# Earlier schedule for the last group's transposes and output projection (ScalarE, VectorE, TensorE)

A Trainium2 kernel in raw Bass, reviewed for correctness before it was run.

## The reference

~~~python
import jax
import jax.numpy as jnp
from jax import lax
import numpy as np
D_MODEL = 1024
BATCH = 1
SEQ = 256
DEPTH = 2
CHUNK = 64
N_MIXERS = 2
RMS_EPS = 1e-6
SWA_WINDOW = 128
SWA_CHUNKS = SWA_WINDOW // CHUNK
A_HEADS = 16
A_KV_HEADS = 4
A_GROUP = A_HEADS // A_KV_HEADS
A_HEAD_DIM = 64
A_Q_DIM = A_HEADS * A_HEAD_DIM
A_KV_DIM = A_KV_HEADS * A_HEAD_DIM
A_QKV_DIM = A_Q_DIM + 2 * A_KV_DIM
B_QK_HEADS = 8
B_V_HEADS = 16
B_HEAD_DIM = 128
B_QK_DIM = B_QK_HEADS * B_HEAD_DIM
B_V_DIM = B_V_HEADS * B_HEAD_DIM
B_CONV_DIM = 2 * B_QK_DIM + B_V_DIM
B_IN_DIM = B_CONV_DIM + B_V_DIM + 2 * B_V_HEADS
CONV_WIDTH = 4
D_FF_DENSE = 2816
N_EXPERTS = 8
TOP_K = 2
D_FF_EXPERT = 3584
kernel_name = 'hybrid_swa_sink_gdn_moe_trunk'
def rmsnorm(x, g):
    xf = x.astype(jnp.float32)
    y = xf * lax.rsqrt(jnp.mean(xf * xf, axis=-1, keepdims=True) + RMS_EPS)
    return (y * g.astype(jnp.float32)).astype(x.dtype)
def l2norm(x):
    return x * lax.rsqrt(jnp.sum(x * x, axis=-1, keepdims=True) + RMS_EPS)
def alibi_slopes():
    return jnp.exp2(-8.0 * jnp.arange(1, A_HEADS + 1, dtype=jnp.float32) / A_HEADS)
def chunk_band(t, nc):
    pad = [(0, 0)] * t.ndim
    parts = []
    for back in range(SWA_CHUNKS - 1, -1, -1):
        pad[1] = (back, 0)
        parts.append(jnp.pad(t, pad)[:, :nc])
    return jnp.concatenate(parts, axis=2)
def swa_sink_attention(h, w_qkv, b_qkv, sinks, w_o):
    bsz, seq, _ = h.shape
    nc = seq // CHUNK
    kb_len = SWA_CHUNKS * CHUNK
    qkv = h @ w_qkv + b_qkv
    q, k, v = jnp.split(qkv, [A_Q_DIM, A_Q_DIM + A_KV_DIM], axis=-1)
    q = q.reshape(bsz, nc, CHUNK, A_KV_HEADS, A_GROUP, A_HEAD_DIM)
    k = k.reshape(bsz, nc, CHUNK, A_KV_HEADS, A_HEAD_DIM)
    v = v.reshape(bsz, nc, CHUNK, A_KV_HEADS, A_HEAD_DIM)
    k_band = chunk_band(k, nc)
    v_band = chunk_band(v, nc)
    scores = jnp.einsum('bnqhgd,bnkhd->bhgnqk', q, k_band).astype(jnp.float32) * (A_HEAD_DIM ** -0.5)
    qi = jnp.arange(CHUNK)[:, None]
    kj = jnp.arange(kb_len)[None, :]
    dist = jnp.abs(qi + (SWA_CHUNKS - 1) * CHUNK - kj).astype(jnp.float32)
    slopes = alibi_slopes().reshape(A_KV_HEADS, A_GROUP, 1, 1, 1)
    scores = scores - slopes * dist
    key_chunk = jnp.arange(nc)[:, None] + kj // CHUNK - (SWA_CHUNKS - 1)
    valid = (key_chunk >= 0)[:, None, :]
    scores = jnp.where(valid, scores, -jnp.inf)
    sink = sinks.astype(jnp.float32).reshape(A_KV_HEADS, A_GROUP, 1, 1, 1)
    m = jnp.maximum(jnp.max(scores, axis=-1, keepdims=True), sink)
    p = jnp.exp(scores - m)
    probs = p / (jnp.sum(p, axis=-1, keepdims=True) + jnp.exp(sink - m))
    out = jnp.einsum('bhgnqk,bnkhd->bnqhgd', probs.astype(v.dtype), v_band)
    return out.reshape(bsz, seq, A_Q_DIM) @ w_o
def causal_depthwise_conv(x, w):
    k_w, ch = w.shape
    return lax.conv_general_dilated(x, w[:, None, :], window_strides=(1,), padding=[(k_w - 1, 0)],
                                    dimension_numbers=('NWC', 'WIO', 'NWC'), feature_group_count=ch)
def chunk_gated_delta_rule(q, k, v, beta, g):
    bsz, seq, nh, dk = q.shape
    dv = v.shape[-1]
    nc = seq // CHUNK
    def to_chunks(t):
        return t.reshape(bsz, nc, CHUNK, nh, -1).transpose(0, 3, 1, 2, 4)
    q, k, v = to_chunks(q), to_chunks(k), to_chunks(v)
    beta = beta.reshape(bsz, nc, CHUNK, nh).transpose(0, 3, 1, 2)
    gc = jnp.cumsum(g.reshape(bsz, nc, CHUNK, nh).transpose(0, 3, 1, 2), axis=-1)
    causal = jnp.tril(jnp.ones((CHUNK, CHUNK), dtype=bool))
    strict = jnp.tril(jnp.ones((CHUNK, CHUNK), dtype=bool), k=-1)
    decay = jnp.exp(jnp.where(causal, gc[..., :, None] - gc[..., None, :], -jnp.inf))
    k_beta = k * beta[..., None]
    a_low = jnp.where(strict, jnp.einsum('bhnid,bhnjd->bhnij', k_beta, k) * decay, 0.0)
    eye = jnp.eye(CHUNK, dtype=q.dtype)
    t_inv = lax.linalg.triangular_solve(eye + a_low, jnp.broadcast_to(eye, a_low.shape),
                                        left_side=True, lower=True, unit_diagonal=True)
    u = t_inv @ (v * beta[..., None])
    w = t_inv @ (k_beta * jnp.exp(gc)[..., None])
    attn_intra = jnp.einsum('bhnid,bhnjd->bhnij', q, k) * decay
    q_dec = q * jnp.exp(gc)[..., None]
    g_last = gc[..., -1]
    k_tail = k * jnp.exp(g_last[..., None] - gc)[..., None]
    def step(state, inp):
        q_n, u_n, w_n, a_n, kt_n, gl_n = inp
        v_new = u_n - w_n @ state
        o_n = q_n @ state + a_n @ v_new
        state = state * jnp.exp(gl_n)[..., None, None] + jnp.swapaxes(kt_n, -1, -2) @ v_new
        return state, o_n
    xs = tuple(jnp.moveaxis(t, 2, 0) for t in (q_dec, u, w, attn_intra, k_tail, g_last))
    state0 = jnp.zeros((bsz, nh, dk, dv), dtype=q.dtype)
    _, o = lax.scan(step, state0, xs)
    return o.transpose(1, 0, 3, 2, 4).reshape(bsz, seq, nh, dv)
def gated_deltanet(h, w_in, conv_w, a_log, dt_bias, norm_g, w_o):
    bsz, seq, _ = h.shape
    proj = h @ w_in
    qkv, z, b, a = jnp.split(proj, [B_CONV_DIM, B_CONV_DIM + B_V_DIM, B_CONV_DIM + B_V_DIM + B_V_HEADS], axis=-1)
    qkv = jax.nn.silu(causal_depthwise_conv(qkv, conv_w)).astype(jnp.float32)
    q, k, v = jnp.split(qkv, [B_QK_DIM, 2 * B_QK_DIM], axis=-1)
    rep = B_V_HEADS // B_QK_HEADS
    q = jnp.repeat(l2norm(q.reshape(bsz, seq, B_QK_HEADS, B_HEAD_DIM)) * (B_HEAD_DIM ** -0.5), rep, axis=2)
    k = jnp.repeat(l2norm(k.reshape(bsz, seq, B_QK_HEADS, B_HEAD_DIM)), rep, axis=2)
    v = v.reshape(bsz, seq, B_V_HEADS, B_HEAD_DIM)
    beta = jax.nn.sigmoid(b.astype(jnp.float32))
    g = -jnp.exp(a_log.astype(jnp.float32)) * jax.nn.softplus(a.astype(jnp.float32) + dt_bias.astype(jnp.float32))
    o = chunk_gated_delta_rule(q, k, v, beta, g)
    o = o * lax.rsqrt(jnp.mean(o * o, axis=-1, keepdims=True) + RMS_EPS) * norm_g.astype(jnp.float32)
    o = o * jax.nn.silu(z.astype(jnp.float32).reshape(bsz, seq, B_V_HEADS, B_HEAD_DIM))
    return o.reshape(bsz, seq, B_V_DIM).astype(h.dtype) @ w_o
def swiglu(h, w_gate, w_up, w_down):
    return (jax.nn.silu(h @ w_gate) * (h @ w_up)) @ w_down
def moe_swiglu(h, w_router, w_gate, w_up, w_down):
    bsz, seq, dm = h.shape
    t = h.reshape(-1, dm)
    logits = (t @ w_router).astype(jnp.float32)
    top_v, top_i = lax.top_k(logits, TOP_K)
    gates = jax.nn.softmax(top_v, axis=-1)
    comb = jnp.sum(jax.nn.one_hot(top_i, N_EXPERTS, dtype=jnp.float32) * gates[..., None], axis=1)
    comb = comb.astype(t.dtype)
    out = jnp.zeros_like(t)
    for e in range(N_EXPERTS):
        out = out + comb[:, e:e + 1] * swiglu(t, w_gate[e], w_up[e], w_down[e])
    return out.reshape(bsz, seq, dm)
def setup_inputs(seed: int = 0) -> dict:
    key = jax.random.key(seed)
    ks = jax.random.split(key, 24)
    n_a = (DEPTH + 1) // 2
    n_b = DEPTH // 2
    f32 = jnp.float32
    def w(k, shape, fan_in):
        return jax.random.normal(k, shape, f32) * (fan_in ** -0.5)
    dt = jnp.exp(jax.random.uniform(ks[9], (n_b, B_V_HEADS), f32, np.log(1e-3), np.log(1e-1)))
    return {
        'x': jax.random.normal(ks[0], (BATCH, SEQ, D_MODEL), f32),
        'norm_g': 1.0 + 0.02 * jax.random.normal(ks[1], (DEPTH, 2, D_MODEL), f32),
        'final_norm_g': 1.0 + 0.02 * jax.random.normal(ks[2], (D_MODEL,), f32),
        'attn_w_qkv': w(ks[3], (n_a, D_MODEL, A_QKV_DIM), D_MODEL),
        'attn_b_qkv': 0.02 * jax.random.normal(ks[4], (n_a, A_QKV_DIM), f32),
        'attn_sinks': 0.5 * jax.random.normal(ks[5], (n_a, A_HEADS), f32),
        'attn_w_o': w(ks[6], (n_a, A_Q_DIM, D_MODEL), A_Q_DIM),
        'dn_w_in': w(ks[7], (n_b, D_MODEL, B_IN_DIM), D_MODEL),
        'dn_conv_w': w(ks[8], (n_b, CONV_WIDTH, B_CONV_DIM), CONV_WIDTH),
        'dn_a_log': jnp.log(jax.random.uniform(ks[10], (n_b, B_V_HEADS), f32, 1.0, 16.0)),
        'dn_dt_bias': dt + jnp.log(-jnp.expm1(-dt)),
        'dn_norm_g': 1.0 + 0.02 * jax.random.normal(ks[11], (n_b, B_HEAD_DIM), f32),
        'dn_w_o': w(ks[12], (n_b, B_V_DIM, D_MODEL), B_V_DIM),
        'ffn_w_gate': w(ks[13], (n_a, D_MODEL, D_FF_DENSE), D_MODEL),
        'ffn_w_up': w(ks[14], (n_a, D_MODEL, D_FF_DENSE), D_MODEL),
        'ffn_w_down': w(ks[15], (n_a, D_FF_DENSE, D_MODEL), D_FF_DENSE),
        'moe_w_router': w(ks[16], (n_b, D_MODEL, N_EXPERTS), D_MODEL),
        'moe_w_gate': w(ks[17], (n_b, N_EXPERTS, D_MODEL, D_FF_EXPERT), D_MODEL),
        'moe_w_up': w(ks[18], (n_b, N_EXPERTS, D_MODEL, D_FF_EXPERT), D_MODEL),
        'moe_w_down': w(ks[19], (n_b, N_EXPERTS, D_FF_EXPERT, D_MODEL), D_FF_EXPERT),
    }
def reference(x, norm_g, final_norm_g, attn_w_qkv, attn_b_qkv, attn_sinks, attn_w_o,
              dn_w_in, dn_conv_w, dn_a_log, dn_dt_bias, dn_norm_g, dn_w_o,
              ffn_w_gate, ffn_w_up, ffn_w_down,
              moe_w_router, moe_w_gate, moe_w_up, moe_w_down):
    for i in range(DEPTH):
        j = i // N_MIXERS
        h = rmsnorm(x, norm_g[i, 0])
        if i % N_MIXERS == 0:
            x = x + swa_sink_attention(h, attn_w_qkv[j], attn_b_qkv[j], attn_sinks[j], attn_w_o[j])
        else:
            x = x + gated_deltanet(h, dn_w_in[j], dn_conv_w[j], dn_a_log[j], dn_dt_bias[j], dn_norm_g[j], dn_w_o[j])
        h = rmsnorm(x, norm_g[i, 1])
        f = i // 2
        if i % 2 == 0:
            x = x + swiglu(h, ffn_w_gate[f], ffn_w_up[f], ffn_w_down[f])
        else:
            x = x + moe_swiglu(h, moe_w_router[f], moe_w_gate[f], moe_w_up[f], moe_w_down[f])
    return rmsnorm(x, final_norm_g)
_drawn_inputs = setup_inputs
def setup_inputs(seed=0):
    import zlib
    import numpy as np
    out = dict(_drawn_inputs(seed))
    spreads = {}
    factors = {}
    for name, (base, spread) in spreads.items():
        noise = np.random.default_rng([zlib.crc32(name.encode()), seed]).standard_normal(out[name].shape)
        drawn = base * np.exp(spread * noise) if base else spread * noise
        out[name] = jnp.asarray(drawn.astype(out[name].dtype))
    for name, factor in factors.items():
        out[name] = (out[name] * factor).astype(out[name].dtype)
    return out
~~~

## The kernel before

This version passed the check below.

Parts that the change does not touch are left out, as marked.

~~~python
from contextlib import ExitStack
import numpy as np
import concourse.bass as bass
from concourse import mybir
ALU = mybir.AluOpType
ACT = mybir.ActivationFunctionType
F32 = mybir.dt.float32
F32R = mybir.dt.float32r
I32 = mybir.dt.int32
U32 = mybir.dt.uint32
AX_X = mybir.AxisListType.X
P = 128
SEQ = 256
TB = SEQ // P
D = 1024
KT = D // P
EPS = 1e-6
CHUNK = 64
NCH = SEQ // CHUNK
HEADS, KV_HEADS, HD = 16, 4, 64
QKV = (HEADS + 2 * KV_HEADS) * HD
PAIRS = HEADS // 2
DFF = 2816
QK_DIM, V_DIM, BH = 1024, 2048, 128
VH = 16
GROUPS = 4
GH = VH // GROUPS
IN_DIM = 2 * QK_DIM + 2 * V_DIM + 2 * VH
NE = 8
FFE = 3584
ECH = FFE // 512
BIG = 1e30
PANEL = 2048
RAW, SPLIT = 6, 3
TABLE = {}
# ... lines 36 to 66 left out
def trunk(nc, x, norm_g, final_norm_g, w_qkv, b_qkv, sinks, w_o, w_in, conv_w, a_log, dt_bias, dn_norm_g,
          dn_w_o, f_gate, f_up, f_down, w_router, e_gate, e_up, e_down, tab, ali, out):
    sems = {}
    psum = [nc.alloc_psum_tensor(f"bank{n}", [P, 512], F32) for n in range(8)]
    bank = [b[:, :] for b in psum]
    base = (nc.sbuf_base + 63) // 64 * 64
    KB = 1024
# ... lines 74 to 80 left out
    X = at("X", TB * D, 112)[:, :].rearrange("p (b d) -> p b d", b=TB)
    tabs = at("tabs", 16 * P, 120)
    par = at("par", 964, 128)
    S = at("S", GH * BH, 131.875)[:, :].rearrange("p (h d) -> p h d", h=GH)
# ... lines 85 to 109 left out
    A = eight("A", 56)
# ... lines 111 to 157 left out
    with ExitStack() as ctx:
        def sem(name):
            if name not in sems:
                sems[name] = ctx.enter_context(nc.semaphore(name))
# ... lines 162 to 177 left out
        P_WO = len(panels)
        for c in range(4):
            rows(w_o, c * 256)
        P_FFN = len(panels)
        FCH = DFF // 256
# ... lines 183 to 188 left out
        P_IN = len(panels)
# ... lines 190 to 194 left out
        P_DNO = len(panels)
# ... lines 196 to 200 left out
            rows(dn_w_o, c * 256)
        P_MOE = len(panels)
        EP = 6 * ECH
        assert EP % RAW == 0 and EP % SPLIT == 0
        def slot(t, n, ring):
            return t[:, (n % ring) * PANEL:(n % ring + 1) * PANEL]
        class Split:
            def __init__(self, one):
                self.one, self.n = one, 0
            def upto(self, n):
                while self.n <= min(n, P_MOE - 1):
                    self.one(self.n, self.n)
                    self.n += 1
        def chunk_panel(sp, it, c, i, src):
            sp.wait_ge(lo_ready, it * EP + c * 6 + (P_MOE + 10 - 12 + i - RAW + 1))
            n = P_MOE + 10 + i
            sp.dma_start(slot(raw, n, RAW).rearrange("p (k n) -> p k n", k=src.shape[1] // P),
                         src.rearrange("a (k p) n -> p (a k) n", p=P)).then_inc(landed[n % RAW], 16)
        SPLIT_AFTER = (3, 4, 5, 6, 6, 7)
        SPLIT_AFTER_LAST = (2, 2, 3, 3, 4, 4)
        def conv_src(t):
            return bank[(4, 5, 2, 3)[t // 2]][:, t % 2 * SEQ:(t % 2 + 1) * SEQ]
        def tap(g, t, w):
            tile = (2 * g + t) if t < 2 else (8 + 2 * g + t - 2) if t < 4 else (16 + 4 * g + t - 4)
            return convw_v[:, w, tile:tile + 1]
        def group_part(g):
            return oall[:, :, g * 512:(g + 1) * 512]
        block = ctx.enter_context(nc.Block())
        @block.sync
        def _(sp):
            sp.dma_start(X, x[0].rearrange("(b p) d -> p b d", p=P)).then_inc(x_loaded, 16)
            sp.dma_start(tabs[:, :], tab).then_inc(tab_loaded, 16)
            sp.dma_start(grow[:, :], norm_g.rearrange("l n (k p) -> (l n k) p", p=P)).then_inc(sem("rows_loaded"), 16)
            sp.dma_start(cwrow[:, :], conv_w[0].rearrange("w (t c) -> (w t) c", c=P)).then_inc(sem("rows_loaded"), 16)
            def panel(n, src, free):
                if free is not None:
                    sp.wait_ge(lo_ready, free)
                k = src.shape[1]
                sp.dma_start(slot(raw, n, RAW).rearrange("p (k n) -> p k n", k=k), src).then_inc(landed[n % RAW], 16)
            def upto(n0, n1):
                for n in range(n0, n1):
                    panel(n, panels[n][0], n - RAW + 1 if n >= RAW else None)
            upto(0, 2)
            sp.dma_start(bqkv[:, :], b_qkv.partition_broadcast(P)[:, 0]).then_inc(loads, 16)
# ... lines 245 to 306 left out
        def _(pool):
# ... lines 308 to 326 left out
            for g in range(GROUPS):
# ... lines 328 to 337 left out
                pool.wait_ge(sem("A_ready"), g + 1)
                for lv in range(1, 6):
                    o = off0 if lv % 2 else off1
                    if lv >= 3:
                        pool.wait_ge(sem("P_psum"), (g * 5 + lv - 2) * 2)
                    m_ = tb_(f"level{lv}").unsqueeze(1).broadcast_to([P, 8, P])
                    pool.tensor_tensor(o, A, m_, ALU.mult).then_inc(sem("off_ready"), 1)
                pool.wait_ge(sem("z_ready"), g + 1)
# ... lines 346 to 357 left out
        def _(act):
# ... lines 359 to 387 left out
            for f in range(10):
                act.wait_ge(sem("head_psum"), f + 1)
                if f < 2:
                    src = bank[f % 4][0:HD, :].rearrange("p (h t) -> p h t", h=2)
                    dst = kT[:, 2 * f:2 * f + 2, CHUNK:]
                else:
                    src = bank[f % 4][0:HD, :].rearrange("p (h n q) -> p h n q", h=2, n=NCH)
                    dst = qT[:, :, 2 * f - 4:2 * f - 2, :].rearrange("p n h q -> p h n q")
# ... lines 396 to 427 left out
            for c in range(FCH + 1):
                if c < FCH:
                    up = P_FFN + (3 * c if c else 1)
                    hi_panels.upto(up + 2)
                    act.wait_ge(panel_used, up + 1)
                    for b in range(TB):
                        i = act.activation(sil[:, b * 256:b * 256 + 256], bank[b][:, 0:256], ACT.Silu, scale=rs[:, b:b + 1])
                    i.then_inc(sem("sil_ready"), 1)
                    hi_panels.upto(up + (3 if c else 2))
                    act.wait_ge(sem("hidT_psum"), c + 1)
                    act.copy(hhi[:, :], bank[2]).then_inc(sem("hhi_ready"), 1)
# ... lines 439 to 461 left out
            def projected(g, part):
# ... lines 463 to 465 left out
                for b in range(TB):
                    if part < 2:
                        i = act.activation((group_part(g), prj_v)[part][:, b, :], bank[6 + b], ACT.Copy, scale=rs[:, b:b + 1])
                    else:
                        i = act.activation(group_part(g)[:, b, :], bank[6 + b], ACT.Silu, scale=rs[:, b:b + 1])
                i.then_inc(sem(("prj_qk_ready", "prj_v_ready", "z_ready")[part]), 1)
            def early_hi(j):
                act.wait_ge(sem("on_psum"), j + 1)
                act.copy(xhi[:, j * 512:(j + 1) * 512], bank[6 + j % 2]).then_inc(sem("onhi_ready"), 1)
            for part in range(2):
                hi_panels.upto(P_IN + 2 * part + 3)
                projected(0, part)
                hi_panels.upto(P_IN + 2 * part + 4)
                if part == 0:
                    gate_sums()
            for g in range(GROUPS):
                nxt = P_IN + 6 * (g + 1)
                more = g + 1 < GROUPS
                for t in range(8):
                    if t % 4 == 0:
                        act.wait_ge(sem("ch_psum"), 2 * g + t // 4 + 1)
                    act.activation(cvall[:, t, :], conv_src(t), ACT.Copy, scale=tap(g, t, 3)).then_inc(sem("tap_ready"), 1)
                projected(g, 2)
                hi_panels.upto(nxt + 2)
                act.wait_ge(sem("conv_ready"), 2 * g + 1)
                act.activation(cvall[:, 0:4, :], cvall[:, 0:4, :], ACT.Silu).then_inc(sem("convs_ready"), 1)
                act.wait_ge(sem("back_psum"), 2 * g + 1)
                for n in range(8):
                    i = act.activation(qkT[:, n, :], bank[4 + n // 4][:, n % 4 * P:(n % 4 + 1) * P], ACT.Square,
                                       accum_out=ss8[:, n:n + 1])
                i.then_inc(sem("sq_ready"), 1)
                for b in range(TB):
                    i = act.copy(qk[:, 4 * b:4 * b + 4, :], four(4 + b))
                i.then_inc(sem("qk_ready"), 1)
                act.wait_ge(sem("conv_ready"), 2 * g + 2)
                act.activation(cvall[:, 4:8, :], cvall[:, 4:8, :], ACT.Silu).then_inc(sem("convs_ready"), 1)
                if more:
                    projected(g + 1, 0)
                else:
                    early_hi(0)
                    early_hi(1)
                act.wait_ge(sem("dec_ready"), g + 1)
                act.activation(dA, dA, ACT.Exp, scale=-1.0)
                act.activation(dT, dT, ACT.Exp).then_inc(sem("decay_ready"), 1)
                act.wait_ge(sem("qkT_psum"), g + 1)
                for b in range(TB):
                    i = act.copy(qkT[:, 4 * b:4 * b + 4, :], four(b))
                i.then_inc(sem("qkT_ready"), 1)
                act.wait_ge(sem("qdT_psum"), g + 1)
                for b in range(TB):
                    i = act.copy(qdecT[:, 4 * b:4 * b + 4, :], four(4 + b))
                i.then_inc(sem("qdT_ready"), 1)
                for b in range(TB):
                    act.wait_ge(sem("TT0_psum"), 2 * g + b + 1)
                    act.copy(TT[:, 4 * b:4 * b + 4, :], four(b)).then_inc(sem("TT0_ready"), 1)
                if more:
                    hi_panels.upto(nxt + SPLIT_AFTER[0])
                else:
                    early_hi(2)
                    early_hi(3)
                for lv in range(1, 6):
                    u = g * 5 + lv - 1
                    for b in range(TB):
                        act.wait_ge(sem("P_psum"), 2 * u + b + 1)
                        act.copy(Pm[:, 4 * b:4 * b + 4, :], four(2 + b)).then_inc(sem("P_ready"), 1)
                    if lv < 5:
                        v_ = g * 4 + lv - 1
                        for b in range(TB):
                            act.wait_ge(sem("T_psum"), 2 * v_ + b + 1)
                            act.copy(T[:, 4 * b:4 * b + 4, :], four(b)).then_inc(sem("T_ready"), 1)
                    if more and lv == 2:
                        projected(g + 1, 1)
                    hi_panels.upto(nxt + (SPLIT_AFTER if more else SPLIT_AFTER_LAST)[lv])
                act.wait_ge(sem("wT_psum"), g + 1)
                for b in range(TB):
                    i = act.copy(wT[:, 4 * b:4 * b + 4, :], four(4 + b))
                i.then_inc(sem("wT_ready"), 1)
                for n in range(NCH):
                    r0 = n % 2 * CHUNK
# ... lines 545 to 547 left out
                    if n % 2:
# ... lines 549 to 555 left out
                        i.then_inc(sem("sq_ready"), 1)
                        hi_panels.upto(nxt + (7 if more else 5) + b)
            act.wait_ge(panel_used, P_DNO + 4)
            for f in range(4, 8):
# ... lines 560 to 628 left out
        def _(dve):
# ... lines 630 to 688 left out
            def largest(n):
# ... lines 690 to 693 left out
                for h in range(2):
                    i = dve.scalar_tensor_tensor(out=sc[:, m, h * 512:(h + 1) * 512], in0=bank[4 + 2 * m + h],
                                                 scalar=HD ** -0.5, in1=abias[:, 1 if n else 0, h * 512:(h + 1) * 512],
                                                 op0=ALU.mult, op1=ALU.add)
                link(i)
# ... lines 699 to 728 left out
            for c in range(FCH + 1):
                if c < FCH:
                    up = P_FFN + (3 * c if c else 1)
                    lo_panels.upto(up + 2)
                    dve.wait_ge(sem("sil_ready"), c + 1)
# ... lines 734 to 737 left out
                    i.then_inc(sem("hid_ready"), 1)
                    lo_panels.upto(up + (3 if c else 2))
                    dve.wait_ge(sem("hhi_ready"), c + 1)
                    dve.tensor_tensor(hlo[:, :], bank[2], hhi[:, :].bitcast(F32), ALU.subtract)\
# ... lines 742 to 766 left out
            lo_panels.upto(P_IN + 4)
            def early_lo(j):
                dve.wait_ge(sem("onhi_ready"), j + 1)
                s_ = slice(j * 512, (j + 1) * 512)
# ... lines 771 to 782 left out
            for g in range(GROUPS):
# ... lines 784 to 788 left out
                        for t in range(4 * half, 4 * half + 4):
                            if w == 2:
                                dve.wait_ge(sem("tap_ready"), 8 * g + t // 2 * 2 + 2)
                            i = dve.scalar_tensor_tensor(out=cvall[:, t, s_:], in0=conv_src(t)[:, 0:SEQ - s_],
                                                         scalar=tap(g, t, w), in1=cvall[:, t, s_:], op0=ALU.mult, op1=ALU.add)
                        if w:
                            link(i)
                    i.then_inc(sem("conv_ready"), 1)
                lo_panels.upto(nxt + 2)
                dve.wait_ge(sem("R_psum"), g + 1)
                for n in range(8):
                    b, h = divmod(n, GH)
                    col = gc[:, b * VH + g * GH + h:b * VH + g * GH + h + 1]
                    r_ = bank[b][:, h * P:(h + 1) * P]
                    dve.scalar_tensor_tensor(out=dA[:, n, :], in0=r_, scalar=col, in1=tb_("off_strict"),
                                             op0=ALU.subtract, op1=ALU.add)
                    i = dve.scalar_tensor_tensor(out=dT[:, n, :], in0=r_, scalar=col, in1=tb_("off_upper"),
                                                 op0=ALU.subtract, op1=ALU.subtract)
                i.then_inc(sem("dec_ready"), 1)
                dve.wait_ge(sem("back_psum"), 2 * g + 2)
                for b in range(TB):
                    be = beta[:, b * VH + g * GH:b * VH + g * GH + GH].unsqueeze(2).broadcast_to([P, GH, P])
                    i = dve.tensor_tensor(vb[:, 4 * b:4 * b + 4, :], bank[2 + b].rearrange("p (n f) -> p n f", n=4), be, ALU.mult)
                i.then_inc(sem("vb_ready"), 1)
                dve.wait_ge(sem("qk_ready"), g + 1)
                dve.wait_ge(sem("rs_ready"), 3 + 3 * g + 1)
                r3 = r8.rearrange("p (b n) -> p b n", b=TB)
                link(dve.tensor_scalar(r3[:, :, 0:2], r3[:, :, 0:2], BH ** -0.5, None, ALU.mult))
                dve.tensor_tensor(qk, qk, r8.unsqueeze(2).broadcast_to([P, 8, P]), ALU.mult).then_inc(sem("qkn_ready"), 1)
                if not more:
                    early_lo(0)
                    early_lo(1)
                dve.wait_ge(sem("decay_ready"), g + 1)
                dve.wait_ge(sem("kk_psum"), g + 1)
                for n in range(8):
                    b, h = divmod(n, GH)
                    kk = bank[2 + b].rearrange("p (k m f) -> p k m f", k=2, m=2)[:, h // 2]
                    dve.scalar_tensor_tensor(out=A[:, n, :], in0=kk[:, 1, :], scalar=beta[:, b * VH + g * GH + h:b * VH + g * GH + h + 1],
                                             in1=dA[:, n, :], op0=ALU.mult, op1=ALU.mult)
                    i = dve.tensor_tensor(attnT[:, n, :], kk[:, 0, :], dT[:, n, :], ALU.mult)
                i.then_inc(sem("A_ready"), 1)
                dve.wait_ge(sem("A_ready"), g + 1)
                link(dve.tensor_tensor(T, A, tb_("level0").unsqueeze(1).broadcast_to([P, 8, P]), ALU.mult))
                dve.tensor_tensor(T, ident.unsqueeze(1).broadcast_to([P, 8, P]), T, ALU.subtract).then_inc(sem("T0_ready"), 1)
                if more:
                    lo_panels.upto(nxt + SPLIT_AFTER[0])
                else:
                    early_lo(2)
                    early_lo(3)
                for lv in range(1, 6):
                    u = g * 5 + lv - 1
                    for b in range(TB):
                        dve.wait_ge(sem("dTT_psum"), 2 * u + b + 1)
                        t_ = TT[:, 4 * b:4 * b + 4, :]
                        dve.tensor_tensor(t_, t_, bank[4 + b].rearrange("p (n f) -> p n f", n=4), ALU.subtract)\
                            .then_inc(sem("TT_ready"), 1)
                    if not more and lv == 3:
                        early_add(0)
                    lo_panels.upto(nxt + (SPLIT_AFTER if more else SPLIT_AFTER_LAST)[lv])
                for n in range(NCH):
                    b = n // 2
                    if n < NCH - 1:
                        dve.wait_ge(sem("s_psum"), g * (NCH - 1) + n + 1)
                        for h in range(GH):
                            ps = bank[3][:, h * P:(h + 1) * P]
                            if n == 0:
                                i = dve.tensor_copy(S[:, h, :], ps)
                            else:
                                col = (n % 2) * 2 * VH + (n // 2) * VH + g * GH + h
                                i = dve.scalar_tensor_tensor(out=S[:, h, :], in0=S[:, h, :], scalar=egl[:, col:col + 1],
                                                             in1=ps, op0=ALU.mult, op1=ALU.add)
                        i.then_inc(sem("S_ready"), 1)
                    if not more and n == 2:
                        early_add(1)
                    if n % 2:
                        dve.wait_ge(sem("rs_ready"), 3 + 3 * g + 2 + b)
                        o3 = otmp[:, :].rearrange("p (h d) -> p h d", h=GH)
                        link(dve.tensor_tensor(o3, bank[b].rearrange("p (h d) -> p h d", h=GH),
                                               r8[:, 0:4].unsqueeze(2).broadcast_to([P, GH, BH]), ALU.mult))
                        z_ = oall[:, b, g * 512:(g + 1) * 512]
                        dve.wait_ge(sem("zg_ready"), g + 1)
                        dve.tensor_tensor(z_, z_, otmp[:, :], ALU.mult).then_inc(sem("o_done"), 1)
                        lo_panels.upto(nxt + (7 if more else 5) + b)
            for f in range(4, 8):
                dve.wait_ge(sem("onhi_ready"), f + 1)
                s_ = slice((f % 4) * 512, (f % 4 + 1) * 512)
                dve.tensor_tensor(xlo[:, s_], bank[f % 4], xhi[:, s_].bitcast(F32), ALU.subtract).then_inc(sem("onlo_ready"), 1)
                lo_panels.upto(P_DNO + f + 2)
            lo_panels.upto(P_MOE - 1)
            dve.wait_ge(sem("early_added"), 2)
            add_y(P_MOE)
            dve.wait_ge(sem("x_ready"), 6)
# ... lines 881 to 1011 left out
        def _(pe):
# ... lines 1013 to 1038 left out
            def row_panel(n, lhs, first, last):
                use(n)
                for b in range(TB):
                    for k in range(2):
                        for h in range(2):
                            i = triple(bank[4 + 2 * b + h], *lhs(k, b), n, slice(k * 1024 + h * 512, k * 1024 + (h + 1) * 512),
                                       first and k == 0, last and k == 1)
                i.then_inc(panel_used, 1)
                return n + 1
            def transposed(h_, norm):
                for j in range(4):
                    if norm == 0:
                        pe.wait_ge(x_loaded, 16)
                    elif norm < 3:
                        pe.wait_ge(sem("x_ready"), 2 * (norm - 1) + j // 2 + 1)
                    else:
                        pe.wait_ge(sem("h_ready"), 1)
                    for kk in range(2):
# ... lines 1057 to 1073 left out
            for f in range(10):
                if f >= 4:
                    pe.wait_ge(sem("head_sb"), f - 3)
                for m in range(2):
                    col = (HEADS + 2 * f + m) * HD if f < 2 else (2 * f - 4 + m) * HD
                    for b in range(TB):
                        i = pe.transpose(bank[f % 4][0:HD, m * SEQ + b * P:m * SEQ + (b + 1) * P],
# ... lines 1081 to 1097 left out
            def attend(c):
# ... lines 1099 to 1102 left out
                for kv in range(KV_HEADS):
                    v_ = qkv[:, c // 2, QKV - 256 + kv * HD:QKV - 256 + (kv + 1) * HD] if c % 2 else \
                        vsh[:, c // 2, kv * HD:(kv + 1) * HD]
                    for r in range(2):
# ... lines 1107 to 1155 left out
            def project(g, i):
                m, b = divmod(i, 2)
                nn = P_IN + 6 * g + m
                if i == 0 and g:
                    pe.wait_ge(sem("z_ready"), g)
                if i == 4:
# ... lines 1162 to 1166 left out
                if m < 2:
                    for k in range(KT):
                        i_ = triple(bank[6 + b][:, m * 256:(m + 1) * 256], *xT(k, b), nn, slice(k * 256, (k + 1) * 256),
                                    k == 0, k == KT - 1)
                else:
                    for k in range(4):
                        kt = m % 2 * 4 + k
                        i_ = triple(bank[6 + b], *xT(kt, b), nn, slice(k * 512, (k + 1) * 512), kt == 0, kt == KT - 1)
                if b == 1:
                    i_.then_inc(panel_used, 1)
            def early_T(j):
                if j < 2:
                    pe.wait_ge(sem("z_ready"), GROUPS)
                else:
                    pe.wait_ge(sem("onlo_ready"), j - 1)
                for kk in range(2):
                    for b in range(TB):
                        k = 2 * j + kk
                        i = pe.transpose(bank[6 + j % 2][:, kk * SEQ + b * P:kk * SEQ + (b + 1) * P],
                                         oall[:, b, k * P:(k + 1) * P], ident)
                i.then_inc(sem("on_psum"), 1)
            def early(i0, i1):
                for i in range(i0, i1):
                    half, gr, b, kk = i // 8, i // 4 % 2, i // 2 % 2, i % 2
                    m = i // 4
                    if i == 0:
                        pe.wait_ge(sem("onlo_ready"), 4)
                    if i == 8:
                        pe.wait_ge(sem("early_added"), half)
                    if i % 4 == 0:
                        use(P_DNO + m)
                    for k in (2 * kk, 2 * kk + 1):
                        i_ = triple(bank[6 + b], *xT(4 * gr + k, b), P_DNO + m, slice(k * 512, (k + 1) * 512),
                                    gr == 0 and k == 0, gr == 1 and k == 3)
                    if i % 4 == 3:
                        i_.then_inc(panel_used, 1)
            EARLY_P = {1: (0, 2), 2: (3, 5), 3: (6, 8), 4: (8, 10), 5: (11, 13)}
            EARLY_T = {1: (2, 3), 2: (5, 6), 4: (10, 11), 5: (13, 14)}
            EARLY_C = {0: (14, 15), 1: (15, 16)}
            for i in range(12):
                project(0, i)
                if i == 3:
                    gate_sums()
            pe.wait_ge(sem("gate_act"), 4)
            for g in range(GROUPS):
                more = g + 1 < GROUPS
                for half in range(2):
                    pe.wait_ge(sem(("prj_qk_ready", "prj_v_ready")[half]), g + 1)
                    for t in range(4 * half, 4 * half + 4):
                        src = (group_part(g), prj_v)[half]
                        for b in range(TB):
                            i = pe.transpose(conv_src(t)[:, b * P:(b + 1) * P], src[:, b, t % 4 * P:(t % 4 + 1) * P], ident)
                    i.then_inc(sem("ch_psum"), 1)
                pe.wait_ge(sem("gm_ready"), g + 1)
                if g:
                    pe.wait_ge(sem("o_done"), TB * g)
                for b in range(TB):
                    i = pe.matmul(bank[b], tb_("ones"), gm[:, 4 * b:4 * b + 4, :], start=True, stop=True)
                i.then_inc(sem("R_psum"), 1)
                for half in range(2):
                    if more:
                        project(g + 1, 2 * half)
                        project(g + 1, 2 * half + 1)
                    else:
                        early_T(half)
                    pe.wait_ge(sem("convs_ready"), 2 * g + half + 1)
                    for t in range(4):
                        for b in range(TB):
                            i = pe.transpose(bank[4 - 2 * half + b][:, t * P:(t + 1) * P],
                                             cvall[:, half * 4 + t, b * P:(b + 1) * P], ident)
                    i.then_inc(sem("back_psum"), 1)
                if more:
                    project(g + 1, 4)
                pe.wait_ge(sem("qkn_ready"), g + 1)
                pe.wait_ge(sem("dec_ready"), g + 1)
                for b in range(TB):
                    for t in range(4):
                        i = pe.transpose(bank[b][:, t * P:(t + 1) * P], qk[:, 4 * b + t, :], ident)
                i.then_inc(sem("qkT_psum"), 1)
                if more:
                    project(g + 1, 5)
                else:
                    early_T(2)
                    early_T(3)
                pe.wait_ge(sem("qkT_ready"), g + 1)
                pe.wait_ge(sem("vb_ready"), g + 1)
                for b in range(TB):
                    for kh in range(2):
                        kq = qkT[:, 4 * b:4 * b + 4, :].rearrange("p (m k) f -> p k m f", m=2)[:, kh]
                        i = pe.matmul(bank[2 + b][:, kh * 256:(kh + 1) * 256], qkT[:, 4 * b + 2 + kh, :], kq,
                                      start=True, stop=True)
                i.then_inc(sem("kk_psum"), 1)
                pe.wait_ge(sem("scaled"), 3 * g + 1)
                for m in range(8):
                    i = pe.transpose(bank[4 + m // 4][:, m % 4 * P:(m % 4 + 1) * P], qdec[:, m, :], ident)
                i.then_inc(sem("qdT_psum"), 1)
                pe.wait_ge(sem("T0_ready"), g + 1)
                for b in range(TB):
                    for h in range(GH):
                        i = pe.transpose(bank[b][:, h * P:(h + 1) * P], T[:, 4 * b + h, :], ident)
                    i.then_inc(sem("TT0_psum"), 1)
                pe.wait_ge(sem("qdT_ready"), g + 1)
                for lv in range(1, 6):
                    u = g * 5 + lv - 1
                    o = off0 if lv % 2 else off1
                    pe.wait_ge(sem("off_ready"), u + 1)
                    for b in range(TB):
                        if lv == 1:
                            pe.wait_ge(sem("TT0_ready"), 2 * g + b + 1)
                        else:
                            pe.wait_ge(sem("TT_ready"), 2 * (u - 1) + b + 1)
                        for h in range(GH):
                            i = pe.matmul(bank[2 + b][:, h * P:(h + 1) * P], o[:, 4 * b + h, :], TT[:, 4 * b + h, :],
                                          start=True, stop=True)
                        i.then_inc(sem("P_psum"), 1)
                    if more:
                        project(g + 1, 5 + lv)
                    else:
                        early(*EARLY_P[lv])
                    for b in range(TB):
                        pe.wait_ge(sem("P_ready"), 2 * u + b + 1)
                        if lv > 1:
                            pe.wait_ge(sem("T_ready"), 2 * (g * 4 + lv - 2) + b + 1)
                        for h in range(GH):
                            i = pe.matmul(bank[4 + b][:, h * P:(h + 1) * P], T[:, 4 * b + h, :], Pm[:, 4 * b + h, :],
                                          start=True, stop=True)
                        i.then_inc(sem("dTT_psum"), 1)
                    if not more and lv in EARLY_T:
                        early(*EARLY_T[lv])
                    if lv < 5:
                        for b in range(TB):
                            pe.wait_ge(sem("TT_ready"), 2 * u + b + 1)
                            for h in range(GH):
                                i = pe.transpose(bank[b][:, h * P:(h + 1) * P], TT[:, 4 * b + h, :], ident)
                            i.then_inc(sem("T_psum"), 1)
                pe.wait_ge(sem("TT_ready"), 2 * (g * 5 + 5))
                pe.wait_ge(sem("scaled"), 3 * g + 3)
                pe.wait_ge(sem("vb_ready"), g + 1)
                for m in range(8):
                    i = pe.matmul(bank[4 + m // 4][:, m % 4 * P:(m % 4 + 1) * P], kbe[:, m, :], TT[:, m, :], start=True, stop=True)
                i.then_inc(sem("wT_psum"), 1)
                for c in range(NCH):
                    b, r0 = c // 2, c % 2 * CHUNK
                    rr = slice(r0, r0 + CHUNK)
                    if c == 0:
                        pe.wait_ge(sem("wT_ready"), g + 1)
                    else:
                        pe.wait_ge(sem("S_ready"), g * (NCH - 1) + c)
                    for h in range(GH):
                        o_ = bank[2][rr, h * P:(h + 1) * P]
                        m = 4 * b + h
                        i = pe.matmul(o_, TT[:, m, rr], vb[:, m, :], start=True, stop=c == 0)
                        if c:
                            i = pe.matmul(o_, wT[:, m, rr], S[:, h, :], start=False, stop=True)
                    i.then_inc(sem("v_psum"), 1)
                    if more and c == 0:
                        project(g + 1, 11)
                    if not more and c in EARLY_C:
                        early(*EARLY_C[c])
                    pe.wait_ge(sem("v_ready"), g * NCH + c + 1)
                    for h in range(GH):
                        o_ = bank[b][rr, h * P:(h + 1) * P]
                        m = 4 * b + h
                        i = pe.matmul(o_, attnT[rr, m, rr], vnew[rr, h, :], start=True, stop=c == 0)
                        if c:
                            i = pe.matmul(o_, qdecT[:, m, rr], S[:, h, :], start=False, stop=True)
                    if c % 2:
                        i.then_inc(sem("o_psum"), 1)
                    if c < NCH - 1:
                        for h in range(GH):
                            i = pe.matmul(bank[3][:, h * P:(h + 1) * P], ktail[rr, 4 * b + h, :], vnew[rr, h, :],
                                          start=True, stop=True)
                        i.then_inc(sem("s_psum"), 1)
            pe.wait_ge(sem("o_done"), TB * GROUPS)
            n += 4
            for f in range(4, 8 + 1):
                if f < 8:
                    for kk in range(2):
                        for b in range(TB):
                            k = 2 * f + kk
                            i = pe.transpose(bank[f % 4][:, kk * SEQ + b * P:kk * SEQ + (b + 1) * P],
                                             oall[:, b, k * P:(k + 1) * P], ident)
                    i.then_inc(sem("on_psum"), 1)
                if f > 4:
                    if f == 5:
                        pe.wait_ge(sem("early_added"), 2)
                    pe.wait_ge(sem("onlo_ready"), f)
                    n = row_panel(n, lambda k, b: xT((2 * (f - 1) + k) % 8, b), f == 5, f == 8)
            transposed(H3, 3)
            pe.wait_ge(sem("hTf_ready"), 4)
            for b in range(TB):
                for k in range(KT):
                    i = pe.matmul(bank[4][:, b * NE:(b + 1) * NE], hTf[:, k, b * P:(b + 1) * P], wr[:, k * NE:(k + 1) * NE],
# ... lines 1360 to 1381 left out
            def down(it, local, more, u, first, last):
                pe.wait_ge(sem("ehlo_ready"), u + 1)
                for m in range(2):
                    nn = P_MOE + local + m
                    pe.wait_ge(lo_ready, it * EP + more * 6 + (nn + 1))
                    for k in range(2):
                        s_ = slice((2 * m + k) * P, (2 * m + k + 1) * P)
                        for h in range(2):
                            i = triple(bank[3 + h], hhi[:, s_], hlo[:, s_], nn, slice(k * 1024 + h * 512, k * 1024 + (h + 1) * 512),
                                       first and m == 0 and k == 0, last and m == 1 and k == 1)
                    i.then_inc(panel_used, 1)
            def hidden_T(u):
# ... lines 1394 to 1453 left out
_INS = ["x", "norm_g", "final_norm_g", "attn_w_qkv", "attn_b_qkv", "attn_sinks", "attn_w_o", "dn_w_in", "dn_conv_w",
        "dn_a_log", "dn_dt_bias", "dn_norm_g", "dn_w_o", "ffn_w_gate", "ffn_w_up", "ffn_w_down", "moe_w_router",
        "moe_w_gate", "moe_w_up", "moe_w_down"]
_SINGLE = ["attn_w_qkv", "attn_w_o", "dn_w_in", "dn_w_o", "ffn_w_gate", "ffn_w_up", "ffn_w_down",
           "moe_w_gate", "moe_w_up", "moe_w_down"]
def kernel(**inputs):
# ... lines 1460 to 1463 left out
    def given(name, a):
        arrays[name] = a
        return nc.dram_tensor(name, a.shape, mybir.dt.from_np(a.dtype), kind="ExternalInput").ap()
    for name in _INS:
        a = given(f"in_{name}_dram", np.ascontiguousarray(inputs[name]))
        args.append(a[0] if name in _SINGLE else a)
    args.append(given("table_dram", table()))
    args.append(given("alibi_dram", alibi()))
    args.append(nc.dram_tensor("out_0_dram", (1, SEQ, D), F32, kind="ExternalOutput").ap())
# ... lines 1473 to 1476 left out
~~~

## The change

In the last DeltaNet group no next-group projection is left to fill TensorE's waits, so the kernel already starts the output projection of the finished heads there. The change begins this work sooner. The four transposed blocks are copied and split right after the z gate and the decay exponentials, and the 16 projection steps are spread over the key products, the inverse levels and the four chunk steps. The panel split schedule and the two early residual additions move to match.

~~~diff
--- before.py
+++ after.py
@@ -216,9 +216,9 @@
             n = P_MOE + 10 + i
             sp.dma_start(slot(raw, n, RAW).rearrange("p (k n) -> p k n", k=src.shape[1] // P),
                          src.rearrange("a (k p) n -> p (a k) n", p=P)).then_inc(landed[n % RAW], 16)
         SPLIT_AFTER = (3, 4, 5, 6, 6, 7)
-        SPLIT_AFTER_LAST = (2, 2, 3, 3, 4, 4)
+        SPLIT_AFTER_LAST = (2, 3, 4, 4, 4, 4)
         def conv_src(t):
             return bank[(4, 5, 2, 3)[t // 2]][:, t % 2 * SEQ:(t % 2 + 1) * SEQ]
         def tap(g, t, w):
             tile = (2 * g + t) if t < 2 else (8 + 2 * g + t - 2) if t < 4 else (16 + 4 * g + t - 4)
@@ -486,8 +486,11 @@
                         act.wait_ge(sem("ch_psum"), 2 * g + t // 4 + 1)
                     act.activation(cvall[:, t, :], conv_src(t), ACT.Copy, scale=tap(g, t, 3)).then_inc(sem("tap_ready"), 1)
                 projected(g, 2)
                 hi_panels.upto(nxt + 2)
+                if not more:
+                    early_hi(0)
+                    early_hi(1)
                 act.wait_ge(sem("conv_ready"), 2 * g + 1)
                 act.activation(cvall[:, 0:4, :], cvall[:, 0:4, :], ACT.Silu).then_inc(sem("convs_ready"), 1)
                 act.wait_ge(sem("back_psum"), 2 * g + 1)
                 for n in range(8):
@@ -500,14 +503,14 @@
                 act.wait_ge(sem("conv_ready"), 2 * g + 2)
                 act.activation(cvall[:, 4:8, :], cvall[:, 4:8, :], ACT.Silu).then_inc(sem("convs_ready"), 1)
                 if more:
                     projected(g + 1, 0)
-                else:
-                    early_hi(0)
-                    early_hi(1)
                 act.wait_ge(sem("dec_ready"), g + 1)
                 act.activation(dA, dA, ACT.Exp, scale=-1.0)
                 act.activation(dT, dT, ACT.Exp).then_inc(sem("decay_ready"), 1)
+                if not more:
+                    early_hi(2)
+                    early_hi(3)
                 act.wait_ge(sem("qkT_psum"), g + 1)
                 for b in range(TB):
                     i = act.copy(qkT[:, 4 * b:4 * b + 4, :], four(b))
                 i.then_inc(sem("qkT_ready"), 1)
@@ -519,11 +522,8 @@
                     act.wait_ge(sem("TT0_psum"), 2 * g + b + 1)
                     act.copy(TT[:, 4 * b:4 * b + 4, :], four(b)).then_inc(sem("TT0_ready"), 1)
                 if more:
                     hi_panels.upto(nxt + SPLIT_AFTER[0])
-                else:
-                    early_hi(2)
-                    early_hi(3)
                 for lv in range(1, 6):
                     u = g * 5 + lv - 1
                     for b in range(TB):
                         act.wait_ge(sem("P_psum"), 2 * u + b + 1)
@@ -804,8 +804,11 @@
                                              op0=ALU.subtract, op1=ALU.add)
                     i = dve.scalar_tensor_tensor(out=dT[:, n, :], in0=r_, scalar=col, in1=tb_("off_upper"),
                                                  op0=ALU.subtract, op1=ALU.subtract)
                 i.then_inc(sem("dec_ready"), 1)
+                if not more:
+                    early_lo(0)
+                    early_lo(1)
                 dve.wait_ge(sem("back_psum"), 2 * g + 2)
                 for b in range(TB):
                     be = beta[:, b * VH + g * GH:b * VH + g * GH + GH].unsqueeze(2).broadcast_to([P, GH, P])
                     i = dve.tensor_tensor(vb[:, 4 * b:4 * b + 4, :], bank[2 + b].rearrange("p (n f) -> p n f", n=4), be, ALU.mult)
@@ -815,10 +818,10 @@
                 r3 = r8.rearrange("p (b n) -> p b n", b=TB)
                 link(dve.tensor_scalar(r3[:, :, 0:2], r3[:, :, 0:2], BH ** -0.5, None, ALU.mult))
                 dve.tensor_tensor(qk, qk, r8.unsqueeze(2).broadcast_to([P, 8, P]), ALU.mult).then_inc(sem("qkn_ready"), 1)
                 if not more:
-                    early_lo(0)
-                    early_lo(1)
+                    early_lo(2)
+                    early_lo(3)
                 dve.wait_ge(sem("decay_ready"), g + 1)
                 dve.wait_ge(sem("kk_psum"), g + 1)
                 for n in range(8):
                     b, h = divmod(n, GH)
@@ -831,19 +834,16 @@
                 link(dve.tensor_tensor(T, A, tb_("level0").unsqueeze(1).broadcast_to([P, 8, P]), ALU.mult))
                 dve.tensor_tensor(T, ident.unsqueeze(1).broadcast_to([P, 8, P]), T, ALU.subtract).then_inc(sem("T0_ready"), 1)
                 if more:
                     lo_panels.upto(nxt + SPLIT_AFTER[0])
-                else:
-                    early_lo(2)
-                    early_lo(3)
                 for lv in range(1, 6):
                     u = g * 5 + lv - 1
                     for b in range(TB):
                         dve.wait_ge(sem("dTT_psum"), 2 * u + b + 1)
                         t_ = TT[:, 4 * b:4 * b + 4, :]
                         dve.tensor_tensor(t_, t_, bank[4 + b].rearrange("p (n f) -> p n f", n=4), ALU.subtract)\
                             .then_inc(sem("TT_ready"), 1)
-                    if not more and lv == 3:
+                    if not more and lv == 2:
                         early_add(0)
                     lo_panels.upto(nxt + (SPLIT_AFTER if more else SPLIT_AFTER_LAST)[lv])
                 for n in range(NCH):
                     b = n // 2
@@ -857,9 +857,9 @@
                                 col = (n % 2) * 2 * VH + (n // 2) * VH + g * GH + h
                                 i = dve.scalar_tensor_tensor(out=S[:, h, :], in0=S[:, h, :], scalar=egl[:, col:col + 1],
                                                              in1=ps, op0=ALU.mult, op1=ALU.add)
                         i.then_inc(sem("S_ready"), 1)
-                    if not more and n == 2:
+                    if not more and n == 3:
                         early_add(1)
                     if n % 2:
                         dve.wait_ge(sem("rs_ready"), 3 + 3 * g + 2 + b)
                         o3 = otmp[:, :].rearrange("p (h d) -> p h d", h=GH)
@@ -1199,11 +1199,8 @@
                         i_ = triple(bank[6 + b], *xT(4 * gr + k, b), P_DNO + m, slice(k * 512, (k + 1) * 512),
                                     gr == 0 and k == 0, gr == 1 and k == 3)
                     if i % 4 == 3:
                         i_.then_inc(panel_used, 1)
-            EARLY_P = {1: (0, 2), 2: (3, 5), 3: (6, 8), 4: (8, 10), 5: (11, 13)}
-            EARLY_T = {1: (2, 3), 2: (5, 6), 4: (10, 11), 5: (13, 14)}
-            EARLY_C = {0: (14, 15), 1: (15, 16)}
             for i in range(12):
                 project(0, i)
                 if i == 3:
                     gate_sums()
@@ -1236,8 +1233,11 @@
                                              cvall[:, half * 4 + t, b * P:(b + 1) * P], ident)
                     i.then_inc(sem("back_psum"), 1)
                 if more:
                     project(g + 1, 4)
+                else:
+                    early_T(2)
+                    early_T(3)
                 pe.wait_ge(sem("qkn_ready"), g + 1)
                 pe.wait_ge(sem("dec_ready"), g + 1)
                 for b in range(TB):
                     for t in range(4):
@@ -1245,18 +1245,19 @@
                 i.then_inc(sem("qkT_psum"), 1)
                 if more:
                     project(g + 1, 5)
                 else:
-                    early_T(2)
-                    early_T(3)
+                    early(0, 2)
                 pe.wait_ge(sem("qkT_ready"), g + 1)
                 pe.wait_ge(sem("vb_ready"), g + 1)
                 for b in range(TB):
                     for kh in range(2):
                         kq = qkT[:, 4 * b:4 * b + 4, :].rearrange("p (m k) f -> p k m f", m=2)[:, kh]
                         i = pe.matmul(bank[2 + b][:, kh * 256:(kh + 1) * 256], qkT[:, 4 * b + 2 + kh, :], kq,
                                       start=True, stop=True)
                 i.then_inc(sem("kk_psum"), 1)
+                if not more:
+                    early(2, 6)
                 pe.wait_ge(sem("scaled"), 3 * g + 1)
                 for m in range(8):
                     i = pe.transpose(bank[4 + m // 4][:, m % 4 * P:(m % 4 + 1) * P], qdec[:, m, :], ident)
                 i.then_inc(sem("qdT_psum"), 1)
@@ -1281,19 +1282,17 @@
                         i.then_inc(sem("P_psum"), 1)
                     if more:
                         project(g + 1, 5 + lv)
                     else:
-                        early(*EARLY_P[lv])
+                        early(5 + lv, 6 + lv)
                     for b in range(TB):
                         pe.wait_ge(sem("P_ready"), 2 * u + b + 1)
                         if lv > 1:
                             pe.wait_ge(sem("T_ready"), 2 * (g * 4 + lv - 2) + b + 1)
                         for h in range(GH):
                             i = pe.matmul(bank[4 + b][:, h * P:(h + 1) * P], T[:, 4 * b + h, :], Pm[:, 4 * b + h, :],
                                           start=True, stop=True)
                         i.then_inc(sem("dTT_psum"), 1)
-                    if not more and lv in EARLY_T:
-                        early(*EARLY_T[lv])
                     if lv < 5:
                         for b in range(TB):
                             pe.wait_ge(sem("TT_ready"), 2 * u + b + 1)
                             for h in range(GH):
@@ -1320,10 +1319,10 @@
                             i = pe.matmul(o_, wT[:, m, rr], S[:, h, :], start=False, stop=True)
                     i.then_inc(sem("v_psum"), 1)
                     if more and c == 0:
                         project(g + 1, 11)
-                    if not more and c in EARLY_C:
-                        early(*EARLY_C[c])
+                    if not more and c in (0, 3):
+                        early(11 if c == 0 else 15, 12 if c == 0 else 16)
                     pe.wait_ge(sem("v_ready"), g * NCH + c + 1)
                     for h in range(GH):
                         o_ = bank[b][rr, h * P:(h + 1) * P]
                         m = 4 * b + h
@@ -1336,8 +1335,10 @@
                         for h in range(GH):
                             i = pe.matmul(bank[3][:, h * P:(h + 1) * P], ktail[rr, 4 * b + h, :], vnew[rr, h, :],
                                           start=True, stop=True)
                         i.then_inc(sem("s_psum"), 1)
+                        if not more:
+                            early(12 + c, 13 + c)
             pe.wait_ge(sem("o_done"), TB * GROUPS)
             n += 4
             for f in range(4, 8 + 1):
                 if f < 8:
~~~

## The check

The check is the build for the chip, then a run in the instruction-level simulator with its race detector on. The run must end, and the outputs must be finite and agree with the reference within bounds. The ways it can end:

A. it passes
B. a data race: two accesses to the same memory (SBUF, PSUM or DRAM) that nothing orders, a PSUM bank conflict among them
C. a semaphore race: a wait that different increments can meet, or an increment or clear that is not ordered with a wait and can change what the wait sees
D. deadlock or hang: instructions wait on each other for ever, whether the build finds the cycle, the simulator stops, or the run times out
E. NaN or inf turns up in an output or on the way
F. wrong values: finite, but they differ from the reference by more than the check allows
G. a read of memory that was never written or still holds another tile's data, or an access out of bounds
H. the build refuses the kernel: no space, an operand or instruction that the hardware rules do not allow, or a check of the builder such as low-precision accumulation
I. the chip stops the program with an error

## The review, before the run

All suspicions concern the last trip, g = 3, where `more` is False. Earlier groups run unchanged code. At the start of that trip `convs_ready` and `back_psum` are at 6, and `on_psum`, `onhi_ready` and `onlo_ready` are at 0.

**Least trusted place: `early_hi(1)` on ScalarE against the `half` loop on TensorE.** ScalarE now runs `projected(3, 2)`, which raises `z_ready` to 4, then `hi_panels.upto(nxt + 2)`, then `early_hi(0)` and `early_hi(1)`. Only after these does it reach `act.wait_ge(sem("conv_ready"), 2 * g + 1)` and the first Silu, which raises `convs_ready` to 7.

`early_hi(j)` begins with `act.wait_ge(sem("on_psum"), j + 1)`. So `early_hi(0)` needs `on_psum` at 1 and `early_hi(1)` needs it at 2.

The TensorE loop was not edited. Its order at g = 3 is:
- half 0: `early_T(0)` waits for `z_ready` 4 and raises `on_psum` to 1.
- half 0: `pe.wait_ge(sem("convs_ready"), 2 * g + half + 1)` waits for 7.
- half 0: four tiles are transposed back and `back_psum` goes to 7.
- half 1: `early_T(1)` raises `on_psum` to 2.

`early_hi(0)` therefore passes, and `onhi_ready` becomes 1. `early_hi(1)` needs `on_psum` 2, which TensorE signals only after `convs_ready` 7. That value comes only from the Silu behind `early_hi(1)` in ScalarE's own program. Each engine waits for the other.

No other increment in the shown code breaks the cycle. `on_psum` rises only in `early_T` and in the later f loop on TensorE. `convs_ready` rises only at the two Silus of a group. The old order was sound because `early_hi(1)` followed both Silus, so TensorE could pass half 0 and reach `early_T(1)`.

VectorE does not help. It finishes both conv halves, the decay inputs and `early_lo(0)`, then stops in `early_lo(1)` on `onhi_ready` 2. The Trainium skill's "Debugging Trainium Hangs" names an unsatisfiable set of semaphore waits as a kernel-level cause of a hang, and this is one.

**Other places checked, supposing that wait were satisfied:**
- `xhi` overwrite: `projected(3, 2)` follows the group's last projection matmuls, so `early_hi` does not overwrite operands still being read.
- Banks 6 and 7: `early_T(0)` and `early_T(1)` wait for `z_ready` at `GROUPS`. `early_T(2)` and `early_T(3)` wait for `onlo_ready` 1 and 2, after the previous block's split. `early(0, 2)` waits for `onlo_ready` 4.
- Second pair: ScalarE runs `early_hi(2)` and `early_hi(3)` after the decay Exp. TensorE issues `early_T(2)` and `early_T(3)` before waiting for `qkn_ready`. VectorE runs `early_lo(0)` and `early_lo(1)` before waiting for `back_psum` 8. There is no cycle here.
- Step coverage: 0–1, 2–5, then 6 to 10 over the five levels, 11 and 12 at c = 0, 13, 14, and 15 at c = 3. Each step occurs once and in order; c = 3 does not reach the `early(12 + c, 13 + c)` call inside `c < NCH - 1`.
- Residual addition: step 7 falls at level 2 before `dTT_psum`. VectorE calls `early_add(0)` after its level-2 subtraction. Step 8, which waits for `early_added` 1, is at level 3. `early_add(1)` at n = 3 follows step 15, which precedes TensorE's `v_ready` wait at c = 3.
- Split ring of three: panel `P_DNO+3` is split at level 1 after panel 0's last step (3). Panel `P_DNO+4` is split at level 2 after step 7. Panels 5 and 6 follow steps 11 and 15.
- `EARLY_P`, `EARLY_T` and `EARLY_C` are removed together with their shown uses. Shapes, dtypes and arithmetic are unchanged.

A race or wrong values would need execution past the stall. The engines stop in the last DeltaNet group, before the MoE layer and the output.

Chances: A 2%, B 1%, C 1%, D 94%, E 0.5%, F 0.5%, G 0.5%, H 0.3%, I 0.2%.

Forecast: D

## The result

The version deadlocked.

~~~text
DeadlockException: Deadlock detected!
simulate(): machine quiescent with 68 timeline(s) still parked — deadlock:
  core 0 I-1483: parked on SemWait { wait: SyncWait { sync_type: semaphore, id: 180, ant_name: Some("on_psum"), wait_mode: sem_ge_imm, wait_value: Some(2), wait_reg: None }, receive_overhead_ns: 8 }
  core 0 I-1485: parked on DeviceAcquire { device: Engine { engine: Activation, component: WAIT_STAGE }, role: OTHER, parts: DeviceParts { mask: 65535, mode: 0 } }
  core 0 I-1487: parked on DeviceAcquire { device: Engine { engine: Activation, component: WAIT_STAGE }, role: OTHER, parts: DeviceParts { mask: 65535, mode: 0 } }
  core 0 I-1488: parked on DeviceAcquire { device: Engine { engine: Activation, component: WAIT_STAGE }, role: OTHER, parts: DeviceParts { mask: 65535, mode: 0 } }
  core 0 I-1489: parked on DeviceAcquire { device: Engine { engine: Activation, component: WAIT_STAGE }, role: OTHER, parts: DeviceParts { mask: 65535, mode: 0 } }
  core 0 I-1490: parked on DeviceAcquire { device: Engine { engine: Activation, component: WAIT_STAGE }, role: OTHER, parts: DeviceParts { mask: 65535, mode: 0 } }
  core 0 I-1491: parked on DeviceAcquire { device: Engine { engine: Activation, component: WAIT_STAGE }, role: OTHER, parts: DeviceParts { mask: 65535, mode: 0 } }
  core 0 I-1492: parked on DeviceAcquire { device: Engine { engine: Activation, component: ISSUE_QUEUE }, role: OTHER, parts: DeviceParts { mask: 65535, mode: 0 } }
  core 0 I-1492: parked on DeviceAcquire { device: Engine { engine: Activation, component: SEQ }, role: OTHER, parts: DeviceParts { mask: 65535, mode: 0 } }
  core 0 I-2654: parked on SemWait { wait: SyncWait { sync_type: semaphore, id: 181, ant_name: Some("onhi_ready"), wait_mode: sem_ge_imm, wait_value: Some(2), wait_reg: None }, receive_overhead_ns: 7 }
  core 0 I-2656: parked on DeviceAcquire { device: Engine { engine: DVE, component: WAIT_STAGE }, role: OTHER, parts: DeviceParts { mask: 65535, mode: 0 } }
  core 0 I-2657: parked on DeviceAcquire { device: Engine { engine: DVE, component: WAIT_STAGE }, role: OTHER, parts: DeviceParts { mask: 65535, mode: 0 } }
  core 0 I-2659: parked on DeviceAcquire { device: Engine { engine: DVE, component: WAIT_STAGE }, role: OTHER, parts: DeviceParts { mask: 65535, mode: 0 } }
  core 0 I-270: parked on SemWait { wait: SyncWait { sync_type: semaphore, id: 116, ant_name: Some("o_done"), wait_mode: sem_ge_imm, wait_value: Some(8), wait_reg: None }, receive_overhead_ns: 0 }
[cut]
~~~

## The repair

A later version passed the same check. Against the failing version:

~~~diff
--- before.py
+++ after.py
@@ -1218,20 +1218,21 @@
                 if g:
                     pe.wait_ge(sem("o_done"), TB * g)
                 for b in range(TB):
                     i = pe.matmul(bank[b], tb_("ones"), gm[:, 4 * b:4 * b + 4, :], start=True, stop=True)
                 i.then_inc(sem("R_psum"), 1)
                 for half in range(2):
                     if more:
                         project(g + 1, 2 * half)
                         project(g + 1, 2 * half + 1)
-                    else:
-                        early_T(half)
+                    elif half == 0:
+                        early_T(0)
+                        early_T(1)
                     pe.wait_ge(sem("convs_ready"), 2 * g + half + 1)
                     for t in range(4):
                         for b in range(TB):
                             i = pe.transpose(bank[4 - 2 * half + b][:, t * P:(t + 1) * P],
                                              cvall[:, half * 4 + t, b * P:(b + 1) * P], ident)
                     i.then_inc(sem("back_psum"), 1)
                 if more:
                     project(g + 1, 4)
                 else:
~~~

## Why

The fault is a wait cycle between ScalarE and TensorE in the last group, g = 3, where `more` is False. The change moved `early_hi(0)` and `early_hi(1)` in ScalarE's program and left the matching `early_T(half)` calls on TensorE where they were.

**ScalarE, code order at g = 3.**
- `projected(g, 2)` raises `z_ready` to 4, and `hi_panels.upto(nxt + 2)` follows.
- `early_hi(0)` and `early_hi(1)` run next. Each starts with `act.wait_ge(sem("on_psum"), j + 1)`, so they need 1 and 2.
- Only then come `act.wait_ge(sem("conv_ready"), 2 * g + 1)` and the first of the group's two conv Silus, which raises `convs_ready` from 6 to 7.

**TensorE, code order at g = 3.**
- Half 0: `early_T(0)` waits for `z_ready` 4 and raises `on_psum` to 1.
- Half 0: `pe.wait_ge(sem("convs_ready"), 2 * g + half + 1)` waits for 7. The back transposes follow.
- Half 1: `early_T(1)` raises `on_psum` to 2.

ScalarE waits in `early_hi(1)` for an increment that stands after TensorE's `convs_ready` wait. TensorE waits there for the Silu that stands after `early_hi(1)`. Neither can move. Before the change `early_hi(1)` stood after both conv Silus, so TensorE could pass half 0 and reach `early_T(1)`.

The tool agrees. I-1483 is parked on `on_psum` with `wait_value: Some(2)`, and the entries queued on `engine: Activation` stand behind it. I-2654 is parked on `onhi_ready` at 2, with DVE entries behind it. That is `early_lo(1)`, a follower: VectorE has already done both conv halves, `dec_ready` and `early_lo(0)`. A wait for 2 there also means that `early_hi(0)` completed, so `on_psum` had reached 1.

**The repair.** In TensorE's half loop, `else: early_T(half)` becomes `elif half == 0:` with `early_T(0)` and `early_T(1)`. Both blocks are now transposed before the `convs_ready` wait, so `on_psum` reaches 2 without either of the conv Silus that raise `convs_ready`. ScalarE then passes `early_hi(1)` and reaches the Silu, and VectorE passes `early_lo(1)`.

This cures the fault and does not merely hide it: no wait is removed, and each block is still transposed once. Both calls wait for `z_ready` at `GROUPS`, which follows ScalarE's reads of banks 6 and 7 in `projected(3, 2)`. The back transposes use banks 4, 5, 2 and 3, so the earlier write to bank 7 does not meet them. Every line of the repair serves this fault.

The rest of the change is untouched by the repair, and the later version passed. The new `SPLIT_AFTER_LAST`, the second pair of early blocks, the re-spread `early` steps and the moved `early_add` calls stand outside the cycle, and the passing version keeps them. Moving `early_hi(1)` and `early_lo(1)` back to their old places would be another way to break the cycle (not run).

**Not settled.** The printed list is cut and contains no entry that names TensorE, so TensorE's stop at `convs_ready` 7 comes from the code. I-270 waits for `o_done` 8 on an engine that the text does not name. It cannot be TensorE's own wait for 8, which stands after `early_T(1)`. It is most likely a follower.

## On a chip

The fault would also hang a chip, because each engine meets its waits in program order and, in the code shown, every further increment of the two semaphores stands behind one of the two waits. The Trainium skill's "Debugging Trainium Hangs" lists an unsatisfiable set of semaphore waits as a kernel-level cause of a hang. No run on a chip is shown.

## The review in hindsight

The review was right, and it named the same wait that the tool reports: `early_hi(1)` on `on_psum` 2.

The deciding step was to set the moved ScalarE calls against the half loop on TensorE that the diff did not edit, with real counts: `on_psum` 1 before the `convs_ready` wait for 7, and `on_psum` 2 only after it. It then looked for another increment of either semaphore that could break the cycle and found none in the code shown. It also placed VectorE correctly as stopped in `early_lo(1)` on `onhi_ready` 2, which is the tool's I-2654.

Its findings of safety for the second pair of blocks, the step coverage, the split ring and the residual additions concern lines that the passing version keeps. That run gives no reason to doubt them. No real flaw shows.

## What to carry to other kernels

When a wait is moved earlier in one engine's program, find the increment that meets it and list every wait that stands before that increment on the producing engine. If one of those needs a signal that now stands after the moved wait, the two engines stop for ever. Include producer loops that the diff does not touch: here the consumer took two blocks back to back while the producer still issued one per half, with a wait in between.
